# Re-interleaving the first head pair across ScalarE, TensorE and VectorE, with the prompt and sample selection rounds redistributed around it

A Trainium2 kernel in raw Bass, reviewed for correctness before it was run.

## The reference

~~~python
import jax, jax.numpy as jnp
from jax import lax
import numpy as np
D_MODEL = 2048
BATCH = 1
SEQ = 512
DEPTH = 1
DEC_BATCH = 8
DEC_SEQ = 4
PAST_LEN = 1024
PAGE_SIZE = 128
N_HEADS = 8
HEAD_DIM = 128
ATTN_WIDTH = N_HEADS * HEAD_DIM
ROT_DIM = HEAD_DIM // 4
ROPE_THETA = 500000.0
IDX_HEADS = 16
IDX_DIM = 64
IDX_ROT_DIM = IDX_DIM // 4
TOPK_MAX = 256
Q_BLOCK = 128
POOL_WINDOWS = (2, 4, 8, 16)
N_POOL_GROUPS = len(POOL_WINDOWS)
POOL_WIDTH = D_MODEL - ATTN_WIDTH
POOL_GROUP_DIM = POOL_WIDTH // N_POOL_GROUPS
POOL_STATE = max(POOL_WINDOWS) - 1
MIX_WIDTH = ATTN_WIDTH + POOL_WIDTH
IN_SPLITS = (ATTN_WIDTH, ATTN_WIDTH, ATTN_WIDTH, ATTN_WIDTH,
             IDX_HEADS * IDX_DIM, IDX_DIM, IDX_HEADS, POOL_WIDTH, POOL_WIDTH)
IN_COLS = sum(IN_SPLITS)
DEEPNORM_ALPHA = (2 * DEPTH) ** 0.25
DEEPNORM_BETA = (8 * DEPTH) ** -0.25
LN_EPS = 1e-5
kernel_name = 'hybrid_dsa_pool_decode_step'
def _rope(x, pos, rot):
    half = rot // 2
    freqs = ROPE_THETA ** (-jnp.arange(half, dtype=jnp.float32) * (2.0 / rot))
    ang = pos.astype(jnp.float32)[:, None] * freqs[None, :]
    shape = (1, pos.shape[0]) + (1,) * (x.ndim - 3) + (half,)
    cos = jnp.cos(ang).reshape(shape)
    sin = jnp.sin(ang).reshape(shape)
    xr = x[..., :rot].astype(jnp.float32)
    x1, x2 = xr[..., :half], xr[..., half:]
    rotated = jnp.concatenate([x1 * cos - x2 * sin, x1 * sin + x2 * cos], axis=-1).astype(x.dtype)
    return jnp.concatenate([rotated, x[..., rot:]], axis=-1)
def _project(x, pos, w_in):
    B, T, _ = x.shape
    h = jnp.einsum('btd,dc->btc', x, w_in)
    pts = np.cumsum(IN_SPLITS)[:-1].tolist()
    q, k, v, ga, qi, ki, wi, u, gb = jnp.split(h, pts, axis=-1)
    q = _rope(q.reshape(B, T, N_HEADS, HEAD_DIM), pos, ROT_DIM)
    k = _rope(k.reshape(B, T, N_HEADS, HEAD_DIM), pos, ROT_DIM)
    v = v.reshape(B, T, N_HEADS, HEAD_DIM)
    qi = _rope(qi.reshape(B, T, IDX_HEADS, IDX_DIM), pos, IDX_ROT_DIM)
    ki = _rope(ki, pos, IDX_ROT_DIM)
    return q, k, v, ga, qi, ki, wi, u, gb
def _index_scores(qi, wi, ki):
    s = jnp.einsum('bthd,bsd->bths', qi.astype(jnp.float32), ki.astype(jnp.float32))
    scale = (IDX_DIM ** -0.5) * (IDX_HEADS ** -0.5)
    return jnp.einsum('bths,bth->bts', jax.nn.relu(s), wi.astype(jnp.float32)) * scale
def _sparse_attend(q, k_sel, v_sel, valid):
    s = jnp.einsum('bthd,btkhd->bthk', q.astype(jnp.float32), k_sel.astype(jnp.float32)) * (HEAD_DIM ** -0.5)
    s = jnp.where(valid[:, :, None, :], s, -jnp.inf)
    p = jax.nn.softmax(s, axis=-1)
    o = jnp.einsum('bthk,btkhd->bthd', p, v_sel.astype(jnp.float32))
    return o.astype(q.dtype)
def _prompt_attention(q, k, v, qi, ki, wi):
    B, S = q.shape[0], q.shape[1]
    topk = min(TOPK_MAX, S // 4)
    n_blocks = S // Q_BLOCK
    key_pos = jnp.arange(S)
    bidx = jnp.arange(B)[:, None, None]
    def block(i):
        start = i * Q_BLOCK
        qb = lax.dynamic_slice_in_dim(q, start, Q_BLOCK, axis=1)
        qib = lax.dynamic_slice_in_dim(qi, start, Q_BLOCK, axis=1)
        wib = lax.dynamic_slice_in_dim(wi, start, Q_BLOCK, axis=1)
        qpos = start + jnp.arange(Q_BLOCK)
        scores = _index_scores(qib, wib, ki)
        causal = key_pos[None, :] <= qpos[:, None]
        scores = jnp.where(causal[None], scores, -jnp.inf)
        _, idx = lax.top_k(scores, topk)
        valid = idx <= qpos[None, :, None]
        return _sparse_attend(qb, k[bidx, idx], v[bidx, idx], valid)
    out = lax.map(block, jnp.arange(n_blocks))
    return out.transpose(1, 0, 2, 3, 4).reshape(B, S, N_HEADS, HEAD_DIM)
def _sample_attention(l, q, k_new, v_new, qi, ki_new, wi, cache_k, cache_v, cache_kidx, page_table):
    Bd, T = q.shape[0], q.shape[1]
    past = page_table.shape[1] * PAGE_SIZE
    L = past + T
    topk = min(TOPK_MAX, L // 4)
    ki_past = cache_kidx[l, page_table].reshape(Bd, past, IDX_DIM).astype(ki_new.dtype)
    ki_all = jnp.concatenate([ki_past, ki_new], axis=1)
    scores = _index_scores(qi, wi, ki_all)
    qpos = past + jnp.arange(T)
    causal = jnp.arange(L)[None, :] <= qpos[:, None]
    scores = jnp.where(causal[None], scores, -jnp.inf)
    _, idx = lax.top_k(scores, topk)
    valid = idx <= qpos[None, :, None]
    is_past = (idx < past)[..., None, None]
    bidx = jnp.arange(Bd)[:, None, None]
    pidx = jnp.minimum(idx, past - 1)
    phys_page = page_table[bidx, pidx // PAGE_SIZE]
    offset = pidx % PAGE_SIZE
    nidx = jnp.clip(idx - past, 0, T - 1)
    k_sel = jnp.where(is_past, cache_k[l, phys_page, offset].astype(k_new.dtype), k_new[bidx, nidx])
    v_sel = jnp.where(is_past, cache_v[l, phys_page, offset].astype(v_new.dtype), v_new[bidx, nidx])
    return _sparse_attend(q, k_sel, v_sel, valid)
def _pool_mix(u_ext, n_hist, w_pool, pool_scale):
    B, R, _ = u_ext.shape
    ug = u_ext.astype(jnp.float32).reshape(B, R, N_POOL_GROUPS, POOL_GROUP_DIM)
    cs = jnp.concatenate([jnp.zeros((B, 1, N_POOL_GROUPS, POOL_GROUP_DIM), jnp.float32),
                          jnp.cumsum(ug, axis=1)], axis=1)
    rows = np.arange(n_hist, R)
    outs = []
    for g, w in enumerate(POOL_WINDOWS):
        starts = np.maximum(rows + 1 - w, 0)
        count = jnp.asarray((rows + 1 - starts).astype(np.float32))
        cs_g = cs[:, :, g]
        mean = (cs_g[:, rows + 1] - cs_g[:, starts]) / count[None, :, None]
        outs.append(mean - ug[:, n_hist:, g])
    pooled = jnp.stack(outs, axis=2)
    mixed = jnp.einsum('btgc,gcd->btgd', pooled, w_pool.astype(jnp.float32))
    T = R - n_hist
    return (mixed.reshape(B, T, POOL_WIDTH) * pool_scale.astype(jnp.float32)).astype(u_ext.dtype)
def _combine(x, a, p, ga, gb, w_out, ln_g, ln_b):
    B, T, _ = x.shape
    mixed = jnp.concatenate([a.reshape(B, T, ATTN_WIDTH) * jax.nn.silu(ga),
                             p * jax.nn.silu(gb)], axis=-1)
    h = (DEEPNORM_ALPHA * x + jnp.einsum('btc,cd->btd', mixed, w_out)).astype(jnp.float32)
    mu = jnp.mean(h, axis=-1, keepdims=True)
    var = jnp.mean(jnp.square(h - mu), axis=-1, keepdims=True)
    y = (h - mu) * lax.rsqrt(var + LN_EPS) * ln_g.astype(jnp.float32) + ln_b.astype(jnp.float32)
    return y.astype(x.dtype)
def setup_inputs(seed: int = 0) -> dict:
    key = jax.random.key(seed)
    ks = jax.random.split(key, 13)
    n_pages = PAST_LEN // PAGE_SIZE
    n_pool = (DEC_BATCH * n_pages * 5) // 4
    f32 = jnp.float32
    x_prompt = jax.random.normal(ks[0], (BATCH, SEQ, D_MODEL), f32)
    x_sample = jax.random.normal(ks[1], (DEC_BATCH, DEC_SEQ, D_MODEL), f32)
    cache_k = jax.random.normal(ks[2], (DEPTH, n_pool, PAGE_SIZE, N_HEADS, HEAD_DIM), f32)
    cache_v = jax.random.normal(ks[3], (DEPTH, n_pool, PAGE_SIZE, N_HEADS, HEAD_DIM), f32)
    cache_kidx = jax.random.normal(ks[4], (DEPTH, n_pool, PAGE_SIZE, IDX_DIM), f32)
    state_pool = jax.random.normal(ks[5], (DEPTH, DEC_BATCH, POOL_STATE, POOL_WIDTH), f32)
    page_table = jax.random.permutation(ks[6], n_pool)[:DEC_BATCH * n_pages].reshape(DEC_BATCH, n_pages).astype(jnp.int32)
    col_scale = np.ones((IN_COLS,), np.float32)
    col_scale[2 * ATTN_WIDTH:3 * ATTN_WIDTH] = DEEPNORM_BETA
    w_in = jax.random.normal(ks[7], (DEPTH, D_MODEL, IN_COLS), f32) * (D_MODEL ** -0.5) * jnp.asarray(col_scale)
    w_pool = jax.random.normal(ks[8], (DEPTH, N_POOL_GROUPS, POOL_GROUP_DIM, POOL_GROUP_DIM), f32) * (POOL_GROUP_DIM ** -0.5)
    pool_scale = 1.0 + 0.1 * jax.random.normal(ks[9], (DEPTH, POOL_WIDTH), f32)
    w_out = jax.random.normal(ks[10], (DEPTH, MIX_WIDTH, D_MODEL), f32) * (MIX_WIDTH ** -0.5) * DEEPNORM_BETA
    ln_g = 1.0 + 0.02 * jax.random.normal(ks[11], (DEPTH, D_MODEL), f32)
    ln_b = 0.02 * jax.random.normal(ks[12], (DEPTH, D_MODEL), f32)
    return {'x_prompt': x_prompt, 'x_sample': x_sample, 'cache_k': cache_k, 'cache_v': cache_v,
            'cache_kidx': cache_kidx, 'state_pool': state_pool, 'page_table': page_table,
            'w_in': w_in, 'w_pool': w_pool, 'pool_scale': pool_scale, 'w_out': w_out,
            'ln_g': ln_g, 'ln_b': ln_b}
def reference(x_prompt, x_sample, cache_k, cache_v, cache_kidx, state_pool, page_table,
              w_in, w_pool, pool_scale, w_out, ln_g, ln_b):
    xp, xs = x_prompt, x_sample
    S, T = xp.shape[1], xs.shape[1]
    past = page_table.shape[1] * PAGE_SIZE
    pos_p = jnp.arange(S)
    pos_s = past + jnp.arange(T)
    pk, pv, pki, ppool, sk, sv, ski, spool = [], [], [], [], [], [], [], []
    for l in range(DEPTH):
        q, k, v, ga, qi, ki, wi, u, gb = _project(xp, pos_p, w_in[l])
        a = _prompt_attention(q, k, v, qi, ki, wi)
        p = _pool_mix(u, 0, w_pool[l], pool_scale[l])
        xp = _combine(xp, a, p, ga, gb, w_out[l], ln_g[l], ln_b[l])
        pk.append(k); pv.append(v); pki.append(ki); ppool.append(u[:, -POOL_STATE:])
        q, k, v, ga, qi, ki, wi, u, gb = _project(xs, pos_s, w_in[l])
        a = _sample_attention(l, q, k, v, qi, ki, wi, cache_k, cache_v, cache_kidx, page_table)
        u_ext = jnp.concatenate([state_pool[l].astype(u.dtype), u], axis=1)
        p = _pool_mix(u_ext, POOL_STATE, w_pool[l], pool_scale[l])
        xs = _combine(xs, a, p, ga, gb, w_out[l], ln_g[l], ln_b[l])
        sk.append(k); sv.append(v); ski.append(ki); spool.append(u_ext[:, -POOL_STATE:])
    return (xp, xs, jnp.stack(pk), jnp.stack(pv), jnp.stack(pki), jnp.stack(ppool),
            jnp.stack(sk), jnp.stack(sv), jnp.stack(ski), jnp.stack(spool))
_drawn_inputs = setup_inputs
def setup_inputs(seed=0):
    import zlib
    import numpy as np
    out = dict(_drawn_inputs(seed))
    spreads = {}
    factors = {'cache_k': 3.447,
     'cache_v': 2.674,
     'cache_kidx': 3.067,
     'pool_scale': 3.187,
     'ln_g': 2.904,
     'ln_b': 2.906}
    for name, (base, spread) in spreads.items():
        noise = np.random.default_rng([zlib.crc32(name.encode()), seed]).standard_normal(out[name].shape)
        drawn = base * np.exp(spread * noise) if base else spread * noise
        out[name] = __import__('jax').numpy.asarray(drawn.astype(out[name].dtype))
    for name, factor in factors.items():
        out[name] = (out[name] * factor).astype(out[name].dtype)
    return out
~~~

## The kernel before

This version passed the check below.

Parts that the change does not touch are left out, as marked.

~~~python
from contextlib import ExitStack
import concourse.bass as bass
from concourse import mybir
ALU = mybir.AluOpType
ACT = mybir.ActivationFunctionType
AX = mybir.AxisListType
F32 = mybir.dt.float32
F32R = mybir.dt.float32r
BF16 = mybir.dt.bfloat16
I32 = mybir.dt.int32
P = 128
D = 2048
KC = D // P
NP_ = 512
NB = 8
NT = 4
NS = NB * NT
T = NP_ + NS
HT = T // 2
TT = NP_ // P
H = 8
IH = 16
ID = 64
PAGES = 8
PAST = PAGES * P
L = PAST + NS
TOPK_P = 128
TOPK_S = 256
ROUND = 8
GROUPS = 4
WINDOWS = (2, 4, 8, 16)
HIST = 15
UE = HIST + NT
UW = HIST + NP_ + NB * UE
QUARTERS, SPAN = 4, P // 4
HALF = H // QUARTERS
SCALE = 128.0 ** -0.5
ISCALE = 1.0 / 32.0
ALPHA = 2.0 ** 0.25
EPS = 1e-5
MASKED = -1e30
PICKED = -3e38
Q0, K0, V0, GA0, QI0, KI0, U0, GB0 = 0, 1024, 2048, 3072, 4096, 5120, 5200, 6224
KW = 80
HU = KC // 2
TRI = [0, 128, 384, 768, 1280]
TILE_A, TILE_C, TILE_B, TILE_D = 1, 9, 41, 57
SWAP_I = [*range(8, 16), *range(8), *range(16, 32)]
SWAP_H = [*range(16, 32), *range(16)]
RT = 4 * 12
RS = RT + 6
WT = 20
# ... lines 53 to 99 left out
def layer_program(nc, x_prompt, x_sample, cache_k, cache_v, cache_kidx, state_pool, page_table,
# ... lines 101 to 104 left out
    with ctx:
        def sem(name):
            return ctx.enter_context(nc.semaphore(name))
        def sems(name, n):
            return [sem(f"{name}{j}") for j in range(n)]
        def sb(name, shape, dt=F32, where=ctx):
            return where.enter_context(nc.sbuf_tensor(name, shape, dt))
# ... lines 112 to 163 left out
        with ExitStack() as s:
# ... lines 165 to 170 left out
            U = sb("U", [P, 2, UW], F32, s)
# ... lines 172 to 193 left out
        acc = [ctx.enter_context(nc.psum_tensor(f"acc{j}", [P, 2, 512], F32)) for j in range(2)]
        four = (4, 5, 6, 7)
        bank = {j: ctx.enter_context(nc.psum_tensor(f"bank{j}", [P, 512], F32)) for j in four}
        OUT, SIDE = 8, 9
        bank[OUT], bank[SIDE] = acc[0][:, 0, :], acc[0][:, 1, :]
        dropD = nc.dram_tensor("dropD", [NS, L], F32, kind="Internal").ap()
        wiD = nc.dram_tensor("wiD", [IH, NS], F32, kind="Internal").ap()
# ... lines 201 to 286 left out
        LOOPS = GROUPS - 1
        LATE = KC + 1
# ... lines 289 to 313 left out
        def _(sp):
# ... lines 315 to 334 left out
            BESIDE = 6
# ... lines 336 to 493 left out
        def _(act):
# ... lines 495 to 546 left out
            with act.Fori(0, 4) as i:
                names = rt("r0") + rt("r1")
                for j in range(2):
# ... lines 550 to 553 left out
                    src, copied = projected(TILE_A + j, i, 2)
                    act.activation(halves(raw[:, j]), src, ACT.Copy).then_inc(copied, 1)
                    high(TILE_A + j + 2, 1, i, 2)
            act.wait_ge(wi_out, 16)
            act.dma_start(wiB[:].rearrange("p h t -> p (h t)"),
                          wiD.rearrange("h t -> (h t)").partition_broadcast(P)).then_inc(wi_back, 16)
            def pages_turned(n):
                b = zb(f"T{n}")
                out_of(b, kiPT[:, n % 2, :, :].rearrange("p a k -> p (a k)"), bank_wait(act, b)[:])
            def copy_tile(j, dst):
                src, copied = projected(TILE_C + j)
                act.activation(halves(dst), src, ACT.Copy).then_inc(copied, 1)
            def gate_tile(j, X):
                src, copied = projected(TILE_C + j)
                act.activation(halves(tanhC[:]), src, ACT.Tanh, scale=0.5)
                act.activation(halves(raw[:, X]), src, ACT.Copy).then_inc(copied, 1)
            def values(X, i):
                b, b2 = cb(f"v{X}", i), cb(f"vs{X}", i)
                src = bank_wait(act, b)
# ... lines 573 to 592 left out
            for n, name in enumerate(rt("z")):
                behind.append(zb(name))
                rectify(zb(name), behind[n], (int(name[-1]) + 1) * P, P, turn(RT + n, 2))
            copy_tile(0, raw[:, 0])
            high(TILE_C + 2, 1)
            act.wait_ge(bank_free[bk.slot], bk.read)
# ... lines 599 to 601 left out
            for n in range(NB):
# ... lines 603 to 606 left out
                if n == 1:
                    high(TILE_C + 3, 0)
                    values(0, 0)
                if n == 3:
                    copy_tile(1, raw[:, 1])
                    high(TILE_C + 3, 1)
                if n == 5:
                    high(TILE_C + 4, 0)
                    values(1, 0)
                if n == 7:
                    gate_tile(2, 0)
                    high(TILE_C + 4, 1)
            rectify(zb("Rn"), behind[-2], 512, NS, turn(RS + NB, 2))
            high(TILE_C + 5, 0)
            act.wait_ge(gate_ready, 1)
            gate_tile(3, 1)
            high(TILE_C + 5, 1)
            b = zb("Sn")
            act.wait_ge(bank_free[b.slot], b.read)
            act.wait_ge(kidx_sent, 32)
            def heads(i, last):
                def keys(X):
                    b, b2 = cb(f"k{X}", i), cb(f"ks{X}", i)
                    src = bank_wait(act, b)
                    act.wait_ge(kn_sent, 64 * i + 32 * X + 32)
                    out_of(b, kN[:, 0:TT, :].rearrange("p t d -> p (t d)"), src[:])
                    out_of(b2, kN[0:NS, TT, :], bank_wait(act, b2)[0:NS, 0:P])
                def keys_out(X):
                    b, b2 = cb(f"k{X}", i), cb(f"ks{X}", i)
                    act.wait_ge(bank_free[b.slot], b.read)
                    act.dma_start(p_k[0, 0, :, 2 * i + X, :].rearrange("(t p) d -> p t d", p=P),
                                  kN[:, 0:TT, :]).then_inc(kn_sent, 16)
                    act.wait_ge(bank_free[b2.slot], b2.read)
                    act.dma_start(s_k[0, :, :, 2 * i + X, :].rearrange("b t d -> (b t) d"),
                                  kN[0:NS, TT, :]).then_inc(kn_sent, 16)
                def sample_part(dst, X, src):
                    act.activation(dst[:, 2 * i + X, :], src[:, X, NP_:T], ACT.Copy)
                def exps(X):
                    for t in range(TT):
                        b = cb(f"S{t}{X}", i)
                        act.wait_ge(bank_free[b.slot], b.read)
                        pr = prob[:, TRI[t]:TRI[t + 1]]
                        act.activation(pr, pr, ACT.Exp, bias=stat[:, t:t + 1], scale=-1.0,
                                       accum_out=stat[:, 8 + t:9 + t]).then_inc(exp_ready, 1)
                def probs_turned(X, tiles):
                    for t in tiles:
                        b = cb(f"P{t}{X}", i)
                        src = bank_wait(act, b)
                        if t >= 2:
                            bank_wait(act, cb(f"O{t - 2}{X}", i))
                        out_of(b, probT[:, t % 2, 0:t + 1, :].rearrange("p s t -> p (s t)"), src[:, 0:(t + 1) * P])
                j = 4 + 8 * i
                high(TILE_C + j + 2, 0)
                act.wait_ge(gate_ready, 2 * i + 2)
                sample_part(gateS, 0, gate)
                sample_part(gateS, 1, gate)
                copy_tile(j, kT[:, 0])
                high(TILE_C + j + 2, 1)
                high(TILE_C + j + 3, 0)
                keys(0)
                sample_part(kS, 0, kT)
                keys_out(0)
                copy_tile(j + 1, qT[:, 0])
                high(TILE_C + j + 3, 1)
                high(TILE_C + j + 4, 0)
                act.wait_ge(head_ready, 4 * i + 3)
                sample_part(qS, 0, qT)
                exps(0)
                copy_tile(j + 2, kT[:, 1])
                high(TILE_C + j + 4, 1)
                high(TILE_C + j + 5, 0)
                keys(1)
                probs_turned(0, (0, 1))
                sample_part(kS, 1, kT)
                keys_out(1)
                copy_tile(j + 3, qT[:, 1])
                probs_turned(0, (2, 3))
                high(TILE_C + j + 5, 1)
                if last:
                    act.wait_ge(head_ready, 4 * i + 5)
                    sample_part(qS, 1, qT)
                    exps(1)
                    probs_turned(1, range(TT))
                    return
                high(TILE_C + j + 6, 0)
                act.wait_ge(head_ready, 4 * i + 5)
                sample_part(qS, 1, qT)
                exps(1)
                copy_tile(j + 4, raw[:, 0])
                high(TILE_C + j + 6, 1)
                high(TILE_C + j + 7, 0)
                values(0, i + 1)
                probs_turned(1, (0, 1))
                copy_tile(j + 5, raw[:, 1])
                probs_turned(1, (2, 3))
                high(TILE_C + j + 7, 1)
                high(TILE_C + j + 8, 0)
                values(1, i + 1)
                gate_tile(j + 6, 0)
                high(TILE_C + j + 8, 1)
                high(TILE_C + j + 9, 0)
                act.wait_ge(gate_ready, 2 * i + 3)
                gate_tile(j + 7, 1)
                high(TILE_C + j + 9, 1)
            for i in range(4):
                heads(i, i == 3)
            for t in range(TT):
# ... lines 714 to 721 left out
            def key_copied(X, m, g=None):
                b = bb(f"K{2 * m + 1}{X}", g)
                out_of(b, key_slot(2 * m + 1), bank_wait(act, b)[:])
            def exps(n):
                act.wait_ge(max_ready, n + 1)
                act.activation(probS[:], probS[:], ACT.Exp, bias=stat[:, 20:21], scale=-1.0,
                               accum_out=stat[:, 21:22]).then_inc(exps_ready, 1)
            def sample_view(ap, lo, hi):
                return ap[:, HIST + NP_:UW].rearrange("p (b r) -> p b r", b=NB)[:, :, lo:hi]
            def copy_tile(t, g=None):
                src, copied = projected(TILE_B + t, g, 4)
                if t % 4 < 2:
# ... lines 734 to 739 left out
                else:
                    if t == 3:
                        act.wait_ge(gate_ready, H + 2 * g + 1)
                    act.activation(halves(rot[:]), src, ACT.Tanh, scale=0.5)
                    act.activation(halves(raw[:, t - 2]), src, ACT.Copy).then_inc(copied, 1)
            copy_tile(0)
            for m in range(8):
                key_copied("a", m)
            exps(0)
            high(TILE_B + 2, 0)
            high(TILE_B + 2, 1)
            def group(g, last):
# ... lines 752 to 784 left out
                key_copied("b", 2, g)
                copy_tile(1, g)
                high(TILE_B + 3, 0, g, 4)
                last_rows(0)
# ... lines 789 to 795 left out
                key_copied("b", 7, g)
                copy_tile(2, g)
                high(TILE_B + 4, 1, g, 4)
                out_copied("a")
                exps(2 * g + 1)
                if last:
                    probs_copied("b")
                    high(TILE_B + 5, 0, g, 4)
                    copy_tile(3, g)
                    for k in range(H, KC):
                        if k >= KC - 2:
# ... lines 807 to 817 left out
                key_copied("c", 2, g)
                copy_tile(3, g)
                high(TILE_B + 5, 0, g, 4)
                key_copied("c", 3, g)
# ... lines 822 to 826 left out
                key_copied("c", 7, g)
                copy_tile(4, g)
                high(TILE_B + 6, 1, g, 4)
                out_copied("b")
                exps(2 * g + 2)
            with act.Fori(0, LOOPS) as g:
                group(g, False)
# ... lines 834 to 837 left out
            with act.Fori(0, 7) as i:
                for j in range(2):
                    high(TILE_D + j + 2, 0, i, 2)
                    src, copied = projected(TILE_D + j, i, 2)
                    act.activation(halves(raw[:, j]), src, ACT.Copy).then_inc(copied, 1)
                    high(TILE_D + j + 2, 1, i, 2)
            for j in range(2):
                src, copied = projected(TILE_D + 14 + j)
                act.activation(halves(raw[:, j]), src, ACT.Copy).then_inc(copied, 1)
            act.wait_ge(var_ready, 1)
            act.activation(std[:], mv[:, :, 1], ACT.Sqrt).then_inc(std_ready, 1)
# ... lines 849 to 852 left out
        def _(pe):
            for s in (*stage_ready, *stage_free, *acc_copied, *bank_free.values(), *v_free):
                pe.sem_inc(s, 1)
            pe.sem_inc(head_ready, 1)
            for s in (pooled_ready,):
                pe.sem_inc(s, 2)
# ... lines 859 to 911 left out
            def index_products(bank_of, names, slot):
                for name in names:
                    e, t = int(name[-2]), int(name[-1])
                    b = bank_of(name)
                    part = slice(ID * e, ID * e + ID)
                    full(b, pe.matmul(take(b)[:, 0:(t + 1) * P], raw[part, slot, t * P:(t + 1) * P],
                                      kiT[part, 0:(t + 1) * P], start=True, stop=True))
            with pe.Fori(0, 4) as i:
# ... lines 920 to 937 left out
            def rows_scored(n):
# ... lines 939 to 946 left out
                if n + 2 < NB:
                    pages_turned(n + 2)
            def by_token(name, X, i, src):
                for part, lo, hi in (("", 0, NP_), ("s", NP_, T)):
                    b = cb(f"{name}{part}{X}", i)
# ... lines 952 to 979 left out
            copied(TILE_C)
            by_token("v", 0, 0, raw[:, 0])
            unit(TILE_C + 1, 1, quarters=(0,))
            rows_scored(2)
# ... lines 984 to 989 left out
            copied(TILE_C + 1)
            by_token("v", 1, 0, raw[:, 1])
            unit(TILE_C + 2, 1, quarters=(0,))
            rows_scored(6)
# ... lines 994 to 1006 left out
                full(b, last)
            unit(TILE_C + 3, 1, quarters=(0,))
            b = zb("Sn")
            full(b, pe.transpose(take(b)[0:NS, 0:NS], scoreSTn[:], ident[0:NS, 0:NS]))
            unit(TILE_C + 3, 1, quarters=(1,))
            def heads(i, last):
                def scores(X):
                    for t in range(TT):
                        b = cb(f"S{t}{X}", i)
                        full(b, pe.matmul(take(b)[:, 0:(t + 1) * P], qT[:, X, t * P:(t + 1) * P],
                                          kT[:, X, 0:(t + 1) * P], start=True, stop=True))
                def turned(X, t):
                    b = cb(f"P{t}{X}", i)
                    dst = take(b)
                    pe.wait_ge(prob_ready, 8 * i + 4 * X + t + 1)
                    for s in range(t + 1):
                        last = pe.transpose(dst[:, s * P:(s + 1) * P], prob[:, TRI[t] + s * P:TRI[t] + (s + 1) * P], ident)
                    full(b, last)
                def values_of(X, t):
                    bv, bp, b = cb(f"v{X}", i), cb(f"P{t}{X}", i), cb(f"O{t}{X}", i)
                    dst = take(b)
                    pe.wait_ge(bank_free[bv.slot], bv.read)
                    pe.wait_ge(bank_free[bp.slot], bp.read)
                    for s in range(t + 1):
                        last = pe.matmul(dst[:, 0:P], vN[:, X, s, :], probT[:, t % 2, s, :],
                                         start=(s == 0), stop=(s == t))
                    full(b, last)
                j = TILE_C + 4 + 8 * i
                unit(j, 0)
                unit(j, 1)
                unit(j + 1, 0)
                pe.wait_ge(head_ready, 4 * i + 2)
                by_token("k", 0, i, kT[:, 0])
                unit(j + 1, 1)
                unit(j + 2, 0)
                pe.wait_ge(head_ready, 4 * i + 3)
                scores(0)
                unit(j + 2, 1)
                unit(j + 3, 0)
                pe.wait_ge(head_ready, 4 * i + 4)
                by_token("k", 1, i, kT[:, 1])
                turned(0, 0)
                turned(0, 1)
                unit(j + 3, 1)
                values_of(0, 0)
                turned(0, 2)
                values_of(0, 1)
                turned(0, 3)
                unit(j + 4, 0)
                values_of(0, 2)
                values_of(0, 3)
                pe.wait_ge(head_ready, 4 * i + 5)
                scores(1)
                if last:
                    unit(TILE_B, 1)
                    turned(1, 0)
                    turned(1, 1)
                    values_of(1, 0)
                    turned(1, 2)
                    values_of(1, 1)
                    turned(1, 3)
                    values_of(1, 2)
                    values_of(1, 3)
                    return
                unit(j + 4, 1)
                unit(j + 5, 0)
                copied(j + 4)
                by_token("v", 0, i + 1, raw[:, 0])
                turned(1, 0)
                turned(1, 1)
                unit(j + 5, 1)
                values_of(1, 0)
                turned(1, 2)
                values_of(1, 1)
                turned(1, 3)
                unit(j + 6, 0)
                values_of(1, 2)
                values_of(1, 3)
                copied(j + 5)
                by_token("v", 1, i + 1, raw[:, 1])
                unit(j + 6, 1)
                unit(j + 7, 0)
                unit(j + 7, 1)
            for i in range(4):
                heads(i, i == 3)
            def quarter(n, g=None):
                unit(TILE_B + n // 4, n // 2 % 2, g, 4, quarters=(n % 2,))
            def keys_turned(X, m, g=None):
                k = turn(4 * "abc".index(X) + m // 2, 2, g, 8)
                if m % 2 == 0:
                    pe.wait_ge(k_in[k.slot], 32 * k.full)
                for n in (2 * m, 2 * m + 1):
                    b = bb(f"K{n}{X}", g)
# ... lines 1100 to 1105 left out
            def key_products(X, m, g=None):
# ... lines 1107 to 1114 left out
                for j in range(QUARTERS):
                    h = QUARTERS * (m % 2) + j
                    keys = key_slot(2 * m + j // 2)[:, j % 2 * 2 * P:(j % 2 + 1) * 2 * P]
                    last = pe.matmul(bank[st.slot][j * SPAN:(j + 1) * SPAN, pair % 2 * 256:pair % 2 * 256 + 256],
                                     qPad[:, x % 2, h * NS:(h + 1) * NS], keys,
                                     start=(h < QUARTERS), stop=(h >= QUARTERS))
                if m % 4 == 3:
                    full(st, last)
            def new_keys(X, g=None):
                b = bb(f"Sn{X}", g)
                dst = take(b)
                for h in range(H):
                    at = h % QUARTERS * SPAN
                    last = pe.matmul(dst[at:at + SPAN, 0:NS], qPad[:, "abc".index(X) % 2, h * NS:(h + 1) * NS], kS[:, h, :],
                                     start=(h < QUARTERS), stop=(h >= QUARTERS))
                full(b, last)
            def first_tile(chunks, parts):
# ... lines 1132 to 1134 left out
                for k in chunks:
# ... lines 1136 to 1139 left out
                    pe.wait_ge(mix_low, k - HU + 1 if k >= HU else LATE if parts == (1,) else HU + k + 1)
                    for w, values in ((wH, (actH, actL)), (wL, (actH,))):
                        for a in values:
                            for e in parts:
                                last = pe.matmul(acc[t.slot][:, e, 0:HT], w[:, u.slot, k % HU, :],
# ... lines 1145 to 1158 left out
            def group(g, last):
                def probs_turned(X):
                    for n in range(3):
                        b = bb(f"Pt{n}{X}", g)
# ... lines 1163 to 1173 left out
                def value_page(X, p):
                    o = bb(f"O{X}", g)
                    def products(h, probs, values, start, stop):
                        a, j = h // QUARTERS, h % QUARTERS
                        return pe.matmul(bank[o.slot][j * SPAN:j * SPAN + NT, a * P:(a + 1) * P], probs, values,
                                         start=start and a == 0, stop=stop and a == HALF - 1, skip_group_check=True)
                    def column(h):
# ... lines 1181 to 1216 left out
                def pool_mix(e, part):
                    values = U[:, :, HIST:HIST + NP_] if part == "p" else pooledS[:]
                    if e == 0 and part == "p":
                        pe.wait_ge(pooled_ready, 2 * g + 4)
                        pe.wait_ge(wp_in, 16 * g + 16)
                    b = bb(f"m{e}{part}", g)
                    dst = take(b)
                    n = values.shape[-1]
                    for c in range(2):
                        end = pe.matmul(dst[:, 0:n], wp[:, c, e * P:(e + 1) * P], values[:, c, :],
                                        start=(c == 0), stop=(c == 1))
                    full(b, end)
                keys_turned("b", 0, g)
                history(0)
                quarter(5, g)
                probs_turned("a")
                quarter(6, g)
                history(1)
# ... lines 1235 to 1247 left out
                output_turned("a")
                if not last:
                    keys_turned("c", 0, g)
                quarter(13, g)
                probs_turned("b")
                quarter(14, g)
                for m in range(PAGES):
                    if not last and m + 1 < 8:
                        keys_turned("c", m + 1, g)
                    if m == 0:
                        quarter(15, g)
                    elif m in (2, 3, 4, 5) and not last:
                        quarter(14 + m, g)
                    if m in (1, 2, 3, 4):
                        pool_mix((m - 1) // 2, "ps"[(m - 1) % 2])
                    if not last:
                        key_products("c", m, g)
                    if last and m == 5:
# ... lines 1266 to 1269 left out
                if last:
# ... lines 1271 to 1274 left out
                    return
                if not last:
                    new_keys("c", g)
                    quarter(20, g)
# ... lines 1279 to 1284 left out
            def rows(j, i):
# ... lines 1286 to 1288 left out
                for t in range(TT):
                    last = pe.transpose(dst[:, t * P:(t + 1) * P], raw[:, j, t * P:(t + 1) * P], ident)
                full(b, last)
                b = yb(f"ys{j}", i)
                full(b, pe.transpose(take(b)[0:NS, 0:P], raw[:, j, NP_:T], ident))
            with pe.Fori(0, 7) as i:
                for j in range(2):
# ... lines 1296 to 1327 left out
        def _(dve):
# ... lines 1329 to 1356 left out
            own.step(dve.memset(wiN[:, :, 0:2], 0.0))
            dve.memset(raw[:, 1, :], 0.0).then_inc(qi_ready, 1)
            dve.wait_ge(ki_ready, 1)
            b = ab("wi")
# ... lines 1361 to 1370 left out
            with dve.Fori(0, 4) as i:
                own.enter(i, 8)
                names = rt("r0") + rt("r1")
                for j in range(2):
# ... lines 1375 to 1378 left out
                    copied(TILE_A + j, i, 2)
                    own.step(rotate(raw[:, j], raw[:, j], P, irot, SWAP_I))
                    own.wait()
                    dve.tensor_copy(qiN[:, ds(2 * i + j, 1), :].rearrange("p a t -> p (a t)"), raw[:, j, NP_:T]
                                    ).then_inc(qi_ready, 1)
                own.leave(4)
# ... lines 1385 to 1396 left out
            EARLY = (0, 2, 3, 5, 6)
            def make_gate(X):
                dve.scalar_tensor_tensor(gate[:, X, :], tanhC[:], 1.0, raw[:, X, :], ALU.add, ALU.mult
                                         ).then_inc(gate_ready, 1)
            def pick_prompt():
                tiles = [scoreP[:, TRI[t] - P:TRI[t + 1] - P] for t in (1, 2, 3)]
# ... lines 1403 to 1411 left out
            for n in range(NB):
# ... lines 1413 to 1418 left out
                dve.tensor_reduce(scoreST[:, :, cols], v.rearrange("p g h t -> p g t h"), AX.X, ALU.add
                                  ).then_inc(bank_free[b.slot], 1)
                if n in EARLY:
                    pick_prompt()
            copied(TILE_C + 2)
# ... lines 1424 to 1427 left out
            own.step(dve.tensor_tensor(v, v, wiB[0:NS], ALU.mult))
            own.wait()
            b = zb("Rn")
            dve.tensor_reduce(scoreSTn[:], v.rearrange("p h t -> p t h"), AX.X, ALU.add).then_inc(bank_free[b.slot], 1)
            for half in range(2):
                b = zb(f"S{half}")
                dve.tensor_copy(scoreS[:, 512 * half:512 * (half + 1)], bank_wait(dve, b)[0:NS, :]
                                ).then_inc(bank_free[b.slot], 1)
            b = zb("Sn")
            dve.tensor_tensor(scoreS[:, PAST:L], bank_wait(dve, b)[0:NS, 0:NS], newmask, ALU.add
                              ).then_inc(bank_free[b.slot], 1)
            dve.wait_ge(bank_free[b.slot], b.read)
            def pick(scores, top):
                own.wait()
                stand_alone(dve)
                own.step(dve.max(top, scores))
                own.wait()
                stand_alone(dve)
                own.step(dve.match_replace(scores, top, scores, PICKED))
            def rotated(j, dst, X, i):
                copied(TILE_C + 4 + 8 * i + j)
                dve.wait_ge(head_ready, 4 * i + j + 1)
                rotate(dst[0:32, X, :], dst[0:32, X, :], 32, headrot, SWAP_H).then_inc(head_ready, 1)
            def pick_keys(n):
                for _ in range(n):
                    pick(scoreS[:], top8[0:NS, 0, :])
            def picks(n):
                with dve.Fori(0, n) as i:
                    own.enter(i, 6)
                    pick_prompt()
                    own.leave(n)
            picks(2)
            copied(TILE_C + 3)
            make_gate(1)
            picks(3)
            dve.wait_ge(consts_in, 32)
            rotated(0, kT, 0, 0)
            picks(3)
            rotated(1, qT, 0, 0)
            picks(TOPK_P // ROUND - len(EARLY) - 8)
            own.wait()
            own.step(dve.tensor_scalar(keepP[:, P:TRI[4]], scoreP[:], PICKED / 1.5, MASKED, ALU.is_gt, ALU.mult))
            own.step(dve.tensor_copy(keepP[:, 0:P], causal))
            own.step(dve.tensor_scalar(halfscale[:], halfscale[:], 0.5, None, ALU.mult))
            own.wait()
            for i in range(4):
                def softmax(X):
                    for t in range(TT):
                        b = cb(f"S{t}{X}", i)
                        src = bank_wait(dve, b)
                        stand_alone(dve)
                        dve.tensor_tensor_reduce(prob[:, TRI[t]:TRI[t + 1]], src[:, 0:(t + 1) * P],
                                                 keepP[:, TRI[t]:TRI[t + 1]], -SCALE, 3e38, ALU.add, ALU.min,
                                                 stat[:, t:t + 1]).then_inc(bank_free[b.slot], 1)
                    for t in range(TT):
                        dve.wait_ge(exp_ready, 8 * i + 4 * X + t + 1)
                        own.step(dve.reciprocal(stat[:, 16 + t:17 + t], stat[:, 8 + t:9 + t]))
                        own.wait()
                        pr = prob[:, TRI[t]:TRI[t + 1]]
                        dve.tensor_scalar(pr, pr, stat[:, 16 + t:17 + t], None, ALU.mult).then_inc(prob_ready, 1)
                def gated(X, tiles):
                    for t in tiles:
                        b = cb(f"O{t}{X}", i)
                        cols = slice(t * P, (t + 1) * P)
                        dve.scalar_tensor_tensor(mixed[:, ds(2 * i + X, 1), cols].rearrange("p a t -> p (a t)"),
                                                 bank_wait(dve, b)[:, 0:P], 0.5, gate[:, X, cols],
                                                 ALU.mult, ALU.mult).then_inc(bank_free[b.slot], 1)
                late = i == 3
                if i:
                    rotated(0, kT, 0, i)
                    pick_keys(3)
                    rotated(1, qT, 0, i)
                    pick_keys(2 if late else 3)
                softmax(0)
                rotated(2, kT, 1, i)
                gated(0, (0, 1))
                rotated(3, qT, 1, i)
                gated(0, (2, 3))
                softmax(1)
                if not late:
                    pick_keys(4)
                gated(1, range(TT))
                if not late:
                    copied(TILE_C + 10 + 8 * i)
                    dve.wait_ge(gate_ready, 2 * i + 2)
                    make_gate(0)
                    copied(TILE_C + 11 + 8 * i)
                    dve.wait_ge(gate_ready, 2 * i + 3)
                    make_gate(1)
                    pick_keys(1)
            own.wait()
            dve.tensor_scalar(scoreS[:], scoreS[:], PICKED / 1.5, MASKED, ALU.is_gt, ALU.mult).then_inc(drop_ready, 1)
            dve.wait_ge(c_done, 1)
            own.step(dve.memset(U[:, :, 0:HIST], 0.0))
            own.step(dve.memset(qPad[:], 0.0))
            dve.wait_ge(drop_out, 16)
            dve.memset(probS[:], 0.0).then_inc(probS_clear, 1)
            own.wait()
            def queries(x, g=None):
                at = (2 * (0 if g is None else g) + x) * NT
                dve.tensor_copy(qPad[:, x % 2, :].rearrange("p (a c) -> p a c", a=HALF)[:, :, 0:P]
                                .rearrange("p a (j r) -> p a j r", j=QUARTERS)[:, :, :, 0:NT],
                                qS[:, :, ds(at, NT)].rearrange("p (a j) t -> p a j t", a=HALF)
                                ).then_inc(pad_ready, 1)
            def key_copied(X, m, g=None):
                b = bb(f"K{2 * m}{X}", g)
                dve.tensor_copy(key_slot(2 * m), bank_wait(dve, b)[:]).then_inc(bank_free[b.slot], 1)
            def masked(X, n, g=None):
                lo, hi = ((0, 512), (512, PAST), (PAST, L))[n]
                b = bb(f"S{'01n'[n]}{X}", g)
                if n == 0:
                    x = "abc".index(X)
                    dve.wait_ge(mask_in[x % 2], 16 * QUARTERS * ((0 if g is None else g) + x // 2 + 1))
                src = bank_wait(dve, b)
                stand_alone(dve)
                dve.tensor_tensor_reduce(probS[:, lo:hi], src[:, 0:hi - lo], probS[:, lo:hi], -SCALE, 3e38,
                                         ALU.add, ALU.min, stat[:, 16 + n:17 + n]).then_inc(bank_free[b.slot], 1)
                return b
            def softmax_end(X, g=None):
                masked(X, 1, g)
                b = masked(X, 2, g)
                dve.wait_ge(bank_free[b.slot], b.read)
                b = bb(f"S1{X}", g)
                dve.wait_ge(bank_free[b.slot], b.read)
                b = bb(f"S0{X}", g)
                dve.wait_ge(bank_free[b.slot], b.read)
                dve.tensor_reduce(stat[:, 20:21], stat[:, 16:19], AX.X, ALU.min).then_inc(max_ready, 1)
                dve.wait_ge(exps_ready, 2 * (0 if g is None else g) + "abc".index(X) + 1)
                own.step(dve.reciprocal(stat[:, 22:23], stat[:, 21:22]))
# ... lines 1557 to 1566 left out
            def group(g, last):
# ... lines 1568 to 1595 left out
                def make_gate(t):
                    copied(TILE_B + 2 + t, g, 4)
                    dve.scalar_tensor_tensor(raw[:, t, :], rot[:], 1.0, raw[:, t, :], ALU.add, ALU.mult
                                             ).then_inc(gate_ready, 1)
                def pool_out(e, part):
                    cols = slice(0, NP_) if part == "p" else slice(NP_, T)
                    dve.wait_ge(gate_ready, 2 * g + H + e + 1)
                    b = bb(f"m{e}{part}", g)
                    dve.scalar_tensor_tensor(mixed[:, ds(H + 2 * g + e, 1), cols].rearrange("p a t -> p (a t)"),
                                             bank_wait(dve, b)[:, 0:cols.stop - cols.start],
                                             halfscale[:, ds(2 * g + e, 1)], raw[:, e, cols],
                                             ALU.mult, ALU.mult).then_inc(bank_free[b.slot], 1)
                def gated(X):
                    b = bb(f"OT{X}", g)
                    at = (2 * g + "ab".index(X)) * NT
# ... lines 1611 to 1630 left out
                softmax_end("b", g)
                gated("a")
                if last:
                    def mixed_low(n, chunks, cols):
# ... lines 1635 to 1646 left out
                    for k in range(H):
                        mixed_low(H + k + 1, k, slice(0, T - NT))
                    gated("b")
                    mixed_low(LATE, slice(0, H), slice(T - NT, T))
                    return
# ... lines 1652 to 1667 left out
                softmax_end("c", g)
                gated("b")
            with dve.Fori(0, LOOPS) as g:
                own.enter(g, 12)
# ... lines 1672 to 1728 left out
def rotation(dim, rotated, rows):
    import numpy as np
    half = rotated // 2
    pos = np.concatenate([np.arange(NP_), PAST + np.tile(np.arange(NT), NB)]).astype(np.float32)
# ... lines 1733 to 1758 left out
_INS = ["x_prompt", "x_sample", "cache_k", "cache_v", "cache_kidx", "state_pool", "page_table", "w_in", "w_pool",
        "pool_scale", "w_out", "ln_g", "ln_b"]
_OUTS = [("y_prompt", (1, NP_, D)), ("y_sample", (NB, NT, D)), ("p_k", (1, 1, NP_, H, P)), ("p_v", (1, 1, NP_, H, P)),
         ("p_kidx", (1, 1, NP_, ID)), ("p_pool", (1, 1, HIST, H * P)), ("s_k", (1, NB, NT, H, P)),
         ("s_v", (1, NB, NT, H, P)), ("s_kidx", (1, NB, NT, ID)), ("s_pool", (1, NB, HIST, H * P))]
def kernel(**inputs):
# ... lines 1765 to 1773 left out
    args = [nc.dram_tensor(name, a.shape, mybir.dt.from_np(a.dtype), kind="ExternalInput").ap()
            for name, a in arrays.items()]
    args += [nc.dram_tensor(f"out_{name}", shape, F32, kind="ExternalOutput").ap() for name, shape in _OUTS]
# ... lines 1777 to 1780 left out
~~~

## The change

For the first head pair, the projection tiles are pulled ahead of the attention steps, so TensorE and ScalarE keep working while VectorE is still selecting prompt keys. The second key rotation moves into the prompt selection, between two of its loops. The top-k rounds for the decode tokens are spread anew over the four head pairs, to fill VectorE's waiting time and leave the last pair free of them. The order of weight units and of PSUM bank use is kept.

~~~diff
--- before.py
+++ after.py
@@ -670,8 +670,41 @@
                 high(TILE_C + j + 3, 1)
                 high(TILE_C + j + 4, 0)
                 act.wait_ge(head_ready, 4 * i + 3)
                 sample_part(qS, 0, qT)
+                if i == 0:
+                    copy_tile(j + 2, kT[:, 1])
+                    high(TILE_C + j + 4, 1)
+                    high(TILE_C + j + 5, 0)
+                    copy_tile(j + 3, qT[:, 1])
+                    high(TILE_C + j + 5, 1)
+                    keys(1)
+                    exps(0)
+                    sample_part(kS, 1, kT)
+                    keys_out(1)
+                    high(TILE_C + j + 6, 0)
+                    probs_turned(0, (0, 1))
+                    copy_tile(j + 4, raw[:, 0])
+                    probs_turned(0, (2, 3))
+                    high(TILE_C + j + 6, 1)
+                    high(TILE_C + j + 7, 0)
+                    act.wait_ge(head_ready, 4 * i + 5)
+                    sample_part(qS, 1, qT)
+                    exps(1)
+                    copy_tile(j + 5, raw[:, 1])
+                    high(TILE_C + j + 7, 1)
+                    high(TILE_C + j + 8, 0)
+                    values(0, i + 1)
+                    probs_turned(1, (0, 1))
+                    gate_tile(j + 6, 0)
+                    probs_turned(1, (2, 3))
+                    high(TILE_C + j + 8, 1)
+                    high(TILE_C + j + 9, 0)
+                    values(1, i + 1)
+                    act.wait_ge(gate_ready, 2 * i + 3)
+                    gate_tile(j + 7, 1)
+                    high(TILE_C + j + 9, 1)
+                    return
                 exps(0)
                 copy_tile(j + 2, kT[:, 1])
                 high(TILE_C + j + 4, 1)
                 high(TILE_C + j + 5, 0)
@@ -1042,22 +1075,45 @@
                 pe.wait_ge(head_ready, 4 * i + 3)
                 scores(0)
                 unit(j + 2, 1)
                 unit(j + 3, 0)
+                if i == 0:
+                    unit(j + 3, 1)
                 pe.wait_ge(head_ready, 4 * i + 4)
                 by_token("k", 1, i, kT[:, 1])
+                if i == 0:
+                    unit(j + 4, 0)
                 turned(0, 0)
                 turned(0, 1)
-                unit(j + 3, 1)
+                unit(*((j + 3, 1) if i else (j + 4, 1)))
                 values_of(0, 0)
                 turned(0, 2)
                 values_of(0, 1)
                 turned(0, 3)
-                unit(j + 4, 0)
+                unit(*((j + 4, 0) if i else (j + 5, 0)))
                 values_of(0, 2)
                 values_of(0, 3)
                 pe.wait_ge(head_ready, 4 * i + 5)
                 scores(1)
+                if i == 0:
+                    unit(j + 5, 1)
+                    copied(j + 4)
+                    by_token("v", 0, i + 1, raw[:, 0])
+                    unit(j + 6, 0)
+                    turned(1, 0)
+                    turned(1, 1)
+                    unit(j + 6, 1)
+                    values_of(1, 0)
+                    turned(1, 2)
+                    values_of(1, 1)
+                    turned(1, 3)
+                    unit(j + 7, 0)
+                    values_of(1, 2)
+                    values_of(1, 3)
+                    copied(j + 5)
+                    by_token("v", 1, i + 1, raw[:, 1])
+                    unit(j + 7, 1)
+                    return
                 if last:
                     unit(TILE_B, 1)
                     turned(1, 0)
                     turned(1, 1)
@@ -1463,9 +1519,11 @@
             dve.wait_ge(consts_in, 32)
             rotated(0, kT, 0, 0)
             picks(3)
             rotated(1, qT, 0, 0)
-            picks(TOPK_P // ROUND - len(EARLY) - 8)
+            picks(1)
+            rotated(2, kT, 1, 0)
+            picks(TOPK_P // ROUND - len(EARLY) - 9)
             own.wait()
             own.step(dve.tensor_scalar(keepP[:, P:TRI[4]], scoreP[:], PICKED / 1.5, MASKED, ALU.is_gt, ALU.mult))
             own.step(dve.tensor_copy(keepP[:, 0:P], causal))
             own.step(dve.tensor_scalar(halfscale[:], halfscale[:], 0.5, None, ALU.mult))
@@ -1494,28 +1552,39 @@
                                                  ALU.mult, ALU.mult).then_inc(bank_free[b.slot], 1)
                 late = i == 3
                 if i:
                     rotated(0, kT, 0, i)
-                    pick_keys(3)
+                    pick_keys((0, 2, 2, 0)[i])
                     rotated(1, qT, 0, i)
-                    pick_keys(2 if late else 3)
                 softmax(0)
-                rotated(2, kT, 1, i)
-                gated(0, (0, 1))
-                rotated(3, qT, 1, i)
-                gated(0, (2, 3))
+                if i:
+                    rotated(2, kT, 1, i)
+                    gated(0, (0, 1))
+                    rotated(3, qT, 1, i)
+                    gated(0, (2, 3))
+                else:
+                    rotated(3, qT, 1, i)
+                    gated(0, range(TT))
                 softmax(1)
-                if not late:
-                    pick_keys(4)
-                gated(1, range(TT))
+                pick_keys((5, 5, 4, 0)[i])
+                if i:
+                    gated(1, range(TT))
+                    pick_keys((0, 2, 0, 0)[i])
+                else:
+                    gated(1, (0, 1))
                 if not late:
                     copied(TILE_C + 10 + 8 * i)
                     dve.wait_ge(gate_ready, 2 * i + 2)
                     make_gate(0)
+                    if i:
+                        pick_keys((0, 3, 0)[i])
+                    else:
+                        pick_keys(1)
+                        gated(1, (2, 3))
                     copied(TILE_C + 11 + 8 * i)
                     dve.wait_ge(gate_ready, 2 * i + 3)
                     make_gate(1)
-                    pick_keys(1)
+                    pick_keys((3, 3, 0)[i])
             own.wait()
             dve.tensor_scalar(scoreS[:], scoreS[:], PICKED / 1.5, MASKED, ALU.is_gt, ALU.mult).then_inc(drop_ready, 1)
             dve.wait_ge(c_done, 1)
             own.step(dve.memset(U[:, :, 0:HIST], 0.0))
~~~

## The check

The check is the build for the chip, then a run in the instruction-level simulator with its race detector on. The run must end, and the outputs must be finite and agree with the reference within bounds. The ways it can end:

A. it passes
B. a data race: two accesses to the same memory (SBUF, PSUM or DRAM) that nothing orders, a PSUM bank conflict among them
C. a semaphore race: a wait that different increments can meet, or an increment or clear that is not ordered with a wait and can change what the wait sees
D. deadlock or hang: instructions wait on each other for ever, whether the build finds the cycle, the simulator stops, or the run times out
E. NaN or inf turns up in an output or on the way
F. wrong values: finite, but they differ from the reference by more than the check allows
G. a read of memory that was never written or still holds another tile's data, or an access out of bounds
H. the build refuses the kernel: no space, an operand or instruction that the hardware rules do not allow, or a check of the builder such as low-precision accumulation
I. the chip stops the program with an error

## The review, before the run

**PSUM bank order.** For `i == 0` TensorE still takes k0, ks0, S00–S30, k1, ks1, P00, P10, O00, P20, O10, P30, O20, O30, S01–S31, v0, vs0, P01, P11, O01, P21, O11, P31, O21, O31, v1, vs1. That is the old order, so the slot and count tables behind `cb` still fit. Only `unit` calls move.

**Units and weights.** TensorE issues (j+2,1) through (j+7,1) once each, in the old order. ScalarE's `high` calls also keep their order, from (j+4,1) to (j+9,1). The stage and weight counters therefore match.

**Deadlock.** The hidden helpers are assumed to have four rotating banks, two accumulators and weights running two tiles ahead.
- `copy_tile(j + 3, qT[:, 1])` needs unit (j+3,1), which now precedes the wait `head_ready, 4 * i + 4`.
- `rotated(2, kT, 1, 0)` needs only tile j+2. TensorE finishes that tile after `scores(0)`, which needs no bank that VectorE has yet to free.
- k1 takes S00's bank. `softmax(0)` frees all four score banks before it waits for `exp_ready`, so `keys(1)` ahead of `exps(0)` is fine.
- O20 needs `gated(0)` of tile 0, and O21 needs `gated(1)` of tile 0. Both are issued earlier on VectorE.
- `make_gate(0)` needs tile j+6, copied after `probs_turned(1, (0, 1))`. `gate_tile(j + 7, 1)` needs gate_ready 3, which `make_gate(0)` supplies before `gated(1, (2, 3))`.

No cycle was found.

**`head_ready`.** It starts at 1 and each `rotated` adds one in the order 0, 1, 2, 3. The thresholds 2, 3, 4, 5 keep their meaning.

**Buffers.**
- `raw[:, 0]` is rewritten by tile j+4 after gate_ready reached 2, and again by `gate_tile(j + 6, 0)` after the v0 transposes.
- `raw[:, 1]` is likewise protected by the v1 transposes.
- `tanhC` is protected by the gate_ready wait on 3.
- `vN` is overwritten only after v0 or v1 is full, which follows the old products on TensorE.
- One residue remains: `gated(1, (2, 3))` reads `gate[:, 1]`, and `make_gate(1)` then overwrites it. The wait on gate_ready 3 no longer separates the two. Both run in order on VectorE and the read comes first, so this is a small race risk.

**Prompt selection.** Five early rounds plus loops of 2+3+3+1+2 give 16. 16 × 8 = 128 = `TOPK_P`, which is correct.

**Sample selection.** Each `pick` takes eight scores, and `TOPK_S` = 256 needs 32 rounds. The old code had 4+1 = 5, then 3+3+4+1 = 11, then 11, then 3+2 = 5, which is 32. The new code has:
- i=0: 5 + 1 + 3 = 9
- i=1: 2 + 5 + 2 + 3 + 3 = 15
- i=2: 2 + 4 + 0 + 0 + 0 = 6
- i=3: 0

The total is 30, so 240 keys are marked `PICKED`. The closing `tensor_scalar(scoreS[:], ..., PICKED / 1.5, MASKED, ALU.is_gt, ALU.mult)` gives every other key -1e30. Ranks 241 to 256, which the reference keeps, are masked out. This place deserves the least trust.

**Size of the effect.** Index scores and attention logits come from independent data, so the 16 lost keys are a random sixteenth of the softmax support. With `cache_k` scaled by 3.447 the logits have a spread near 3.4, and a few keys dominate each row. About one (token, head) pair in sixteen loses its heaviest key, roughly 16 of 256.

With `cache_v` scaled by 2.674, the attention output is off by about a quarter in rms. After `w_out` that is several percent of the layer-norm input, and `ln_g` near 2.9 brings it to about 0.2 absolute in `y_sample`. Everything stays finite. The other outputs do not depend on this selection. A bound suited to a kernel that splits weights into high and low parts should reject it.

Chances: A 6%, B 8%, C 1%, D 4%, E 1%, F 77%, G 1%, H 1%, I 1%.

Forecast: F.

## The result

The version failed with a data race.

~~~text
RaceCondition: Single-core race (core 0)
WRITE(gate) without proper synchronization with prior op READ(gate) which is DVE instruction #318, but this WRITE is only synchronized with DVE instructions through #316.
Prior Instruction I-12554 : DVE TensorScalarPtr wait:S[bank_full4]>=34 out=[dt.float32@mixed_set+800:[[8704, 128], [1, 128]]] in=[dt.float32@bank4_set:[[512, 128], [1, 128]], 0.5, dt.float32@gate_set+800:[[1088, 128], [1, 128]]] op0=AluOpType.mult reverse0=False op1=AluOpType.mult reverse1=False apply_transpose=False is_tensor_scalar_addr=False is_scalar_tensor_tensor=True is_tensor_tensor_scan=False negate_second_output=False  update:S[bank_free4]++1
Current Instruction I-12559 : DVE TensorScalarPtr wait:S[gate_ready]>=3 out=[dt.float32@gate_set+544:[[1088, 128], [1, 544]]] in=[dt.float32@tanhC_set:[[544, 128], [1, 544]], 1, dt.float32@raw_set+544:[[1088, 128], [1, 544]]] op0=AluOpType.add reverse0=False op1=AluOpType.mult reverse1=False apply_transpose=False is_tensor_scalar_addr=False is_scalar_tensor_tensor=True is_tensor_tensor_scan=False negate_second_output=False  update:S[gate_ready]++1
~~~

## The repair

A later version passed the same check. Against the failing version:

~~~diff
--- before.py
+++ after.py
@@ -1562,30 +1562,33 @@
                     rotated(3, qT, 1, i)
                     gated(0, (2, 3))
                 else:
                     rotated(3, qT, 1, i)
                     gated(0, range(TT))
                 softmax(1)
                 pick_keys((5, 5, 4, 0)[i])
                 if i:
                     gated(1, range(TT))
-                    pick_keys((0, 2, 0, 0)[i])
+                    pick_keys((0, 2, 2, 0)[i])
                 else:
                     gated(1, (0, 1))
                 if not late:
                     copied(TILE_C + 10 + 8 * i)
                     dve.wait_ge(gate_ready, 2 * i + 2)
                     make_gate(0)
                     if i:
                         pick_keys((0, 3, 0)[i])
                     else:
                         pick_keys(1)
                         gated(1, (2, 3))
+                        for t in (2, 3):
+                            b = cb(f"O{t}1", i)
+                            dve.wait_ge(bank_free[b.slot], b.read)
                     copied(TILE_C + 11 + 8 * i)
                     dve.wait_ge(gate_ready, 2 * i + 3)
                     make_gate(1)
                     pick_keys((3, 3, 0)[i])
             own.wait()
             dve.tensor_scalar(scoreS[:], scoreS[:], PICKED / 1.5, MASKED, ALU.is_gt, ALU.mult).then_inc(drop_ready, 1)
             dve.wait_ge(c_done, 1)
             own.step(dve.memset(U[:, :, 0:HIST], 0.0))
             own.step(dve.memset(qPad[:], 0.0))
~~~

## Which parts matter

Each of these was run through the same check:

- only the part of the repair at lines 1571 to 1571 (from `pick_keys((0, 2, 0, 0)[i])`) of the failing version: failed with a data race, as before
- only the part of the repair at lines 1583 to 1583 (from `copied(TILE_C + 11 + 8 * i)`) of the failing version: gave wrong values ("output 0 (1, 512, 2048): relative error 5.825e-07 (under 2e-2 is asked for); farthest at (0, 374, 1537): 11.787467956542969 for 11.78748893737793 / output 1 (8, 4, 2048): relative error 5.356e-02 (under 2e-2 is asked for); farthest at (0, 2, 1087): -3.395237922668457 for -5.136885643005371 / output 2 (1, 1, 512, 8, 128): relative error 4.477e-07 (under 2e-2 is asked for); farthest at (0, 0, 453, 5, 5): -0.7590504884719849 for -0.759054958820343")

## Why

**The fault.** In the trip `i == 0`, VectorE reads `gate[:, 1]` and then overwrites it, and no semaphore wait orders the two. The order after the change is:

1. `gated(1, (0, 1))`
2. `make_gate(0)`, which raises `gate_ready` to 3
3. `pick_keys(1)`
4. `gated(1, (2, 3))`, which reads `gate[:, 1, 256:384]` and `gate[:, 1, 384:512]`
5. `dve.wait_ge(gate_ready, 2 * i + 3)`, a wait for 3
6. `make_gate(1)`, which writes all of `gate[:, 1]`

The tool's operands match this.
- The prior instruction writes `mixed_set+800`, which is 544 + 256: chunk 1, tile 2. It reads `gate_set+800`, the same place in `gate[:, 1]`. That is `gated` for X = 1, t = 2, i = 0.
- The current instruction writes 544 columns at `gate_set+544` and waits for `gate_ready` >= 3. That is `make_gate(1)` of the same trip.

**Why it was ordered before.** Two `make_gate` calls before the loop, one shown and the other taken to be in the lines left out, bring `gate_ready` to 2, so within this trip `make_gate(0)` supplies the 3. In the old code all four `gated(1, ...)` reads came before `make_gate(0)`. Waiting for its increment therefore covered them as earlier VectorE instructions. The change puts two of the reads after `make_gate(0)`, so the same wait now says nothing about them.

The number #316 fits as well. In `pick`, the last `own.wait()` stands between `max` and `match_replace`, and nothing waits after `match_replace`. If each counts as one instruction, `max` is #316, `match_replace` #317 and the tile-2 read #318. The bodies of `own` and `stand_alone` are left out, so this count is consistent with the message but not proved. The tile-3 read has the same gap; the tool names only the first.

**The repair.** Before `make_gate(1)` it adds `dve.wait_ge(bank_free[b.slot], b.read)` for `O21` and `O31`. Those increments are attached to the two reading instructions themselves, so the waits make a real ordering, a cure and not a way round the checker. For later trips nothing was needed, because `gated(1, range(TT))` still precedes `make_gate(0)` there.

**The other line.** `pick_keys((0, 2, 2, 0)[i])` has nothing to do with the race. It repairs a second fault of the same change. The failing version runs 9 + 15 + 6 + 0 = 30 sample rounds where `TOPK_S // ROUND` is 32. The repaired line adds two in trip 2, which gives 9 + 15 + 8 = 32.

**What the part runs decide.** With only the round count repaired, the race remains. With only the waits added, the race is gone and output 1 misses its bound at 5.356e-02 against 2e-2, while the printed outputs 0 and 2 agree to under 1e-6. Both parts are needed, and the race is the one met first.

**Not settled.** Whether one of the two added waits would be enough is not run. The runs also do not show whether the unordered write ever changes a value.

## On a chip

Harm from this race on a chip is not shown: the Trainium skill's page "VectorE: DVE Perf Modes" reports stale data for a read after a write on VectorE without a semaphore, but it measures no write after a read, and VectorE's queue is described as strict FIFO. Since the read is issued first, an overtaking write looks unlikely, though nothing shown rules it out. The two missing selection rounds, a separate fault, are an error in the program's own arithmetic and would give wrong values on a chip too.

## The review in hindsight

The review found the racing pair and still forecast F. It wrote: "The wait on gate_ready 3 no longer separates the two. Both run in order on VectorE and the read comes first, so this is a small race risk." The first sentence is the fault. The second assumes that issue order on one engine counts as ordering, and that was not checked against the kernel's own habits.

The code argued against it. In the lines shown only VectorE's `make_gate` raises `gate_ready`, yet in the loop over head pairs VectorE waits on it itself before each `make_gate`. The `own.wait()` calls inside `pick` and the `bank_free` waits in `softmax_end` are the same kind of wait on VectorE's own work. Such waits would be pointless if program order were enough, and the check runs a race detector.

The count of 30 rounds against 32 was right, and the estimate of several percent of the layer-norm input is in line with the run: with the race alone repaired, output 1 fails at 5.356e-02. That fault came second, because the race stopped the run first.

## What to carry to other kernels

When work is moved within one engine's program, look for waits on semaphores that the same engine increments. Such a wait covers at most the instruction that carries the increment satisfying it and what precedes that instruction, so an access moved past it loses that protection although the wait is unchanged. Do not close a VectorE hazard with issue order alone: the race detector refused it here, and on the chip reads after writes without a semaphore were measured stale. When a change carries two faults, name the one that stops the run first: here the race was reported before any output was compared.
